# A change to a kernel

A Trainium2 kernel in raw Bass. Each change is traced through the code before it is run; then its result is given, and at the end why.

## The inputs

From the reference program:

~~~python
D_MODEL = 1024
BATCH = 1
SEQ = 256
DEPTH = 2
GRID_W = 64
CTX_LEN = 256
N_MIXERS = 2
N_A_LAYERS = (DEPTH + 1) // 2
N_B_LAYERS = DEPTH // 2
D_FF = 2816
N_MOD = 9
EPS = 1e-6
ROPE_BASE = 10000.0
Q_BLOCK = 128
NEG_INF = -1e30
A_HEADS = 8
A_HEAD_DIM = 64
A_V_DIM = 2 * A_HEAD_DIM
A_QKV_COLS = 3 * A_HEADS * A_V_DIM
A_WIDTH = A_HEADS * A_V_DIM
B_Q_HEADS = 16
B_KV_HEADS = 4
B_HEAD_DIM = 64
B_GROUP = B_Q_HEADS // B_KV_HEADS
B_QKV_COLS = (B_Q_HEADS + 2 * B_KV_HEADS) * B_HEAD_DIM
B_WIDTH = B_Q_HEADS * B_HEAD_DIM
WINDOW = 128
BAND_BLOCK = 128
N_BRANCH = 4
A_HEADS_2 = 4
A_HEAD_DIM_2 = 128
A_WIDTH_2 = A_HEADS_2 * A_HEAD_DIM_2
IDX_HEADS = 4
IDX_DIM = 64
TOPK_MAX = 256
CB_WIDTH = 512
CB_CONV = 31
CC_WIDTH = 512
CC_CONV = 3
SB_HEADS = 4
SB_HEAD_DIM = 128
SB_WIDTH = SB_HEADS * SB_HEAD_DIM
FFN_CONV = 3
ROPE_THETA = 500000.0
ROT_FRACTION_DIV = 4
BLOCK_Q = 128
NORM_EPS = 1e-6
N_IN = sum(SPLIT_SIZES)
_drawn_inputs = setup_inputs
def setup_inputs(seed=0):
    out = dict(first_inputs(seed))
    for name, value in second_inputs(seed + 1).items():
        if name != "x":
            out[name + "_2"] = value
    return out
def setup_inputs(seed=0):
    import zlib
    import numpy as np
    out = dict(_drawn_inputs(seed))
    spreads = {}
    factors = {'b_q_gain': 6.836,
     'b_k_gain': 6.495,
     'b_sink': 8.0,
     'g_qa_2': 7.305,
     'g_ka_2': 6.951,
     'g_kidx_2': 3.006,
     'cb_conv_b_2': 2.858,
     'cb_ln_b_2': 5.791}
    for name, (base, spread) in spreads.items():
        noise = np.random.default_rng([zlib.crc32(name.encode()), seed]).standard_normal(out[name].shape)
        drawn = base * np.exp(spread * noise) if base else spread * noise
        out[name] = __import__('jax').numpy.asarray(drawn.astype(out[name].dtype))
    for name, factor in factors.items():
        out[name] = (out[name] * factor).astype(out[name].dtype)
    return out
~~~

## The kernel

This version passes the check below. Parts that the changes do not touch are left out, as marked.

~~~python
import math
from collections import Counter
import numpy as np
import concourse.bass as bass
from concourse import mybir
from concourse.alu_op_type import AluOpType as ALU
F32 = mybir.dt.float32
F32R = mybir.dt.float32r
I32 = mybir.dt.int32
ACT = mybir.ActivationFunctionType
AX = mybir.AxisListType.X
P = 128
D = 1024
KC = D // P
SEQ = 256
CTX = 256
BOTH = SEQ + CTX
DEPTH = 2
D_FF = 2816
PARTS = (slice(0, SEQ), slice(SEQ, BOTH))
FC = D_FF // P
HALF = FC // 2
# ... lines 23 to 35 left out
CC_TAPS = 3
# ... lines 37 to 39 left out
RING = 3
# ... lines 41 to 132 left out
    def __init__(self, name, n, kc, cols, src, by, dmas=1, first=0):
        self.name, self.n, self.kc, self.cols, self.src, self.by = name, n, kc, cols, src, by
        self.dmas, self.first = dmas, first
class Unit:
    def __init__(self, run, j):
        self.run, self.j, self.at = run, j, run.first + j
        self.t0 = run.t0 + j
        self.slot = self.t0 % RING
        self.low = self.t0 % RAWS
        self.count = self.t0 + 1
        self.out = run.f0 + j + 1
def build(nc, x_t, vecs, consts, positions, cond_rows, ada_first, ada_t, pre_wi, pre_wo, post_wi, post_wo, a_w_qkv, a_w_o, b_w_qkv, b_w_o,
# ... lines 145 to 155 left out
    unit_done, hi_ready, lo_ready = (nc.alloc_semaphore(n) for n in ("unit_done", "hi_ready", "lo_ready"))
    stages, counts = [], {}
    units, psum_users, program, ada_units, chunks = [], [], [], [], []
    class Stage:
        def __init__(self, kind, run=None, N=SEQ, h=None, name=None, l=None, gate=None, gain=None, waits=(), x=None, ready=None,
                     after=None, mod=None, layer=None, which=None, wi=None, wo=None, dim=None, dest=None, ch0=0, rot=None, cos=None,
                     sin=None, tiles=None, items=(), scale=None, v=None, out=None, per=None,
                     pair=None, i=None, filler=None, steps=(), conv=None, next=None, early=0, runs=(), beside=(), late=(), pos=0, ahead=None):
            self.late, self.behind, self.angles, self.taps = late, None, None, None
            self.pos, self.select, self.centre, self.late_from = pos, None, None, None
            self.tail = stages[-1] if stages and stages[-1].kind == "heads" else None
            self.opens = stages[-1] if stages and stages[-1].kind == "norm" else None
            self.deferred, self.raw, self.again = None, False, None
            self.leads = None
            self.beside, self.ahead, self.follows, self.begun = beside, ahead, None, 0
            self.kind, self.run, self.N, self.h, self.name, self.l, self.x = kind, run, N, h, name, l, x
            self.gate, self.gain, self.waits, self.ready, self.after, self.mod = gate, gain, waits, ready, after, mod
            self.layer, self.which, self.wi, self.wo, self.pair = layer, which, wi, wo, pair
            self.dim, self.dest, self.ch0, self.rot, self.cos, self.sin = dim, dest, ch0, rot, cos, sin
            self.tiles, self.items, self.scale, self.v, self.i = tiles, items, scale, v, i
            self.out, self.per, self.filler, self.runs, self.steps, self.conv, self.next, self.early = out, per, filler, runs, steps, conv, next, early
            self.b = Counter(counts)
            if kind != "mods":
                stages.append(self)
        def takes(self, **events):
            for name, n in events.items():
                counts[name] = counts.get(name, 0) + n
            return self
    def add(run, filler=()):
        run.t0 = len(units)
        units.extend((run, j) for j in range(run.n))
        run.free = "psum_read_" + run.by
        run.f0 = counts.get(run.free, 0)
# ... lines 189 to 198 left out
        run = Run("ada", len(which) * PER_MOD, ADA_K, ADA_COLS, ada_src, None)
        run.t0 = 0
        ada_units.extend((run, j) for j in range(run.n))
# ... lines 202 to 216 left out
        return s.takes(ada_done=run.n, ada_rows=2 * len(which), ada_turned=len(which), mods_summed=len(which),
                       mods_ready=sum(w in (1, 2, 4, 7, 8) for w in which))
    def mods(layer, which):
        s = Stage("mods", layer=layer, which=which)
        s.first = len(chunks)
        s.steps = [(w, c) for w in which for c in range(KC)]
        chunks.extend((layer, w * KC + c) for w, c in s.steps)
        return s.takes(dot_done=2 * len(s.steps), mods_kept=len(which), mods_ready=sum(w in (1, 2, 4, 7, 8) for w in which))
    def share_of(filler, i, n):
        todo = [(a, k) for a in filler for k in range(len(a.steps))]
# ... lines 227 to 229 left out
    def statistics(N, after):
# ... lines 231 to 234 left out
        return s.takes(squares_ready=sums, square_added=sums, square_summed=len(s.parts), log_ready=len(s.parts),
                       rstd_ready=len(s.parts), lat_done=len(s.parts) - 1 and 2, lat_kept=len(s.parts) - 1 and 2)
    def norm(N, after, mod=None, gain=None, before="ffn_in", raw=False):
        st = statistics(N, after) if after is not None else None
        s = Stage("norm", N=N, after=after, mod=mod, gain=gain, next=before)
        s.parts, s.st, s.raw = PARTS if N == BOTH else (slice(0, N),), st, raw
        n = KC * len(s.parts)
        s.takes(h_lo=n, h_hi_act=n)
# ... lines 243 to 251 left out
        s.parts, raw.again = raw.parts, s
# ... lines 253 to 255 left out
    def ffn(N, wi, wo, gate, fills=((), (), (), ())):
        for half in range(2):
# ... lines 258 to 266 stand in the diff
        u = Stage("heads", i=sum(a.kind == "heads" for a in stages), run=add(run), name=name, N=N, dim=dim, dest=dest, ch0=ch0, rot=rot, cos=cos, sin=sin, gain=gain, h=norms[-1])
# ... lines 268 to 270 left out
        u.takes(head_tables=1 if gain else 0, head_kept=n, head_squares=n if dim else 0, head_sums=n if dim else 0,
                head_log=n if dim else 0, head_rstd=n if dim else 0, head_rotated=n, head_cos=n, head_summed=n, head_done=n)
# ... lines 273 to 275 left out
    def plan_layer0():
        first = statistics(BOTH, None)
        ada(range(0, 2)).first = first
        program.append(("begin", 0))
        norm(BOTH, None, mod=(0, 0))
        x = ffn(BOTH, pre_wi[0], pre_wo[0], (0, 2), fills=([(0, range(2, 4))], [(0, range(4, 5))], [(0, range(5, 8))], []))
        norm(BOTH, x, mod=(0, 1), before="heads")
# ... lines 283 to 289 left out
        s.takes(scores_ready=2 * NI, score_max=NI, neg_max=NI, probs_ready=2 * NI, prob_sums=NI,
                prob2_scaled=NI, attn_ready=NI, attn_turned=NI, turned_copied=NI, out_head=A_HEADS, out_kept=A_HEADS,
                lam_step=4, lam_exp=1, out_squares=A_HEADS, out_sums=A_HEADS, out_log=A_HEADS, out_rstd=A_HEADS, out_full=A_HEADS, out_hi=A_HEADS, out_ready=A_HEADS)
        run = add(Run("dwo", 4, KC, 2 * P, cols_of(a_w_o[0], 0, 2 * P), "dve"))
        x = Stage("proj", run=run, N=BOTH, gate=(0, 5), x="h", ready=("out_ready", s.b["out_ready"]))
        x.begun, s.before = KC - 1, x
        norm(BOTH, x, mod=(0, 2))
# ... lines 297 to 299 left out
        norm(BOTH, x, mod=(1, 0))
        x = ffn(BOTH, pre_wi[1], pre_wo[1], (1, 2), fills=([(1, range(5, 7))], [], [(1, range(7, 9))], []))
        norm(BOTH, x, mod=(1, 1), before="heads")
# ... lines 303 to 310 left out
        s.takes(s_tables=3, s_scores=n, s_max=n, s_neg=n, s_shift=n, s_probs=2 * n, s_sink=n, s_total=n,
                s_rcp=n, s_attn=2 * n, s_turned=2 * n, s_copied=2 * n, s_chunk=n // 2, s_hi=n // 2, s_out=n // 2)
        run = add(Run("gwo", 4, KC, 2 * P, cols_of(b_w_o[0], 0, 2 * P), "dve"))
        x = Stage("proj", run=run, N=SEQ, gate=(1, 5), x="h", ready=("s_out", s.b["s_out"]))
        norm(SEQ, x, mod=(1, 2))
        first = len(stages)
        x = ffn(SEQ, post_wi[1], post_wo[1], (1, 8))
        stages[first].angles = dict(step=counts.get("angle_step", 0), done=counts.get("angle_done", 0))
        counts.update(angle_step=4 * 8 + 3, angle_done=4)
        return x
    def plan_second(l, x):
# ... lines 322 to 327 left out
        g.opens, g.again = unscaled, again
        g.takes(glu_sig=4, glu_kept=2, conv_pad=1, conv_first=2 * CB_TAPS, conv_steps=CB_TAPS, conv_steps_product=CB_TAPS - 1)
# ... lines 330 to 333 left out
        c.takes(cc_gate=4, cc_pad=1, cc_steps=CC_TAPS, cc_steps_product=CC_TAPS - 1, cc_full=4, cc_hi=4, cc_out=4)
# ... lines 335 to 347 left out
        sel.takes(iw_turned=1, iw_kept=1, idx_scores=nt, idx_relu=2 * nt, idx_sum=nt * HEADS2, top_steps=nt * 22, sel_mask=nt)
# ... lines 349 to 352 left out
        def gates_of(i, first=0, n=4):
            return add(Run("gate", n, KC, 2 * P, cols_of(w, OFF["gate"] + i * D + first * 2 * P, 2 * P), "act", first=first))
        def branch_of(i, wo, first=0, n=4):
# ... lines 356 to 366 left out
        a.takes(s_scores=HEADS2, s_masked=HEADS2, s_max=HEADS2, s_neg=HEADS2, s_probs=nt * HEADS2, s_rcp=HEADS2, s_attn=nt * HEADS2,
                s_turned=HEADS2, s_copied=HEADS2, s_chunk=HEADS2, s_hi=HEADS2, s_out=HEADS2)
# ... lines 369 to 383 left out
        n.takes(ln_sum=1, ln_mean=1, ln_mid=4, ln_sq=4, ln_var=1, ln_log=1, ln_rstd=1, ln_out=4, ln_act=4, ln_hi=4, ob_out=4)
# ... lines 385 to 387 left out
        for st, per, at_most in ((g, 2, 4), (c, 2, 12), (q_heads, 1, 2), (v, 1, 2), (a, 1, 4), (ob_gates, 4, CB_TAPS)):
# ... lines 389 to 393 left out
        run = add(Run("merge", 4, KC, 2 * P, cols_of(w_merge[l], 0, 2 * P), "dve"))
        x = Stage("proj", run=run, N=SEQ, x="h", ready=("m_lo", m.b["m_lo"]))
        norm(SEQ, x, gain=f"g_ffn{l}", before="conv_in", raw=True)
# ... lines 397 to 405 stand in the diff
        x_at = plan_second(l, x_at)
    base = (nc.sbuf_base + 63) // 64 * 64
    at = [base]
    def place(name, shape, where=None, dt=F32):
        n = 1
        for d in shape:
            n *= d
        if where is None:
            where = at[0]
            at[0] += (n * 4 + 63) // 64 * 64
        t = nc.alloc_sbuf_tensor_at(name, [P, n], dt, offset=where)
        return t[:, :] if len(shape) == 1 else t[:, :].rearrange("p (a n) -> p a n", a=shape[0])
    raw = [place(f"raw{i}", (SLOT,)) for i in range(RAWS)]
    w_lo = [place(f"w_lo{i}", (SLOT,), base + i * SLOT * 4, F32R) for i in range(RAWS)]
    w_hi = [place(f"w_hi{i}", (SLOT,), dt=F32R) for i in range(RING)]
    chunk_at = at[0]
    chunk_w = [place(f"chunk_w{i}", (D,)) for i in range(2)]
# ... lines 423 to 429 stand in the diff
    stats = place("stats", (64,))
    pos_i = place("pos_i", (1, SEQ), chunk_at, I32)
    rot_gain = place("rot_gain", (2, P))
    ident_r = place("ident_r", (P,), chunk_at + SEQ * 4, F32R)
    band_r = place("band_r", (2 * SEQ,), chunk_at + SEQ * 4 + P * 4, F32R)
    arena = at[0]
# ... lines 436 to 442 stand in the diff
    branch = {n: tuple(over(f"{n}_{half}", 16 + 8 * i + 4 * k, (4, SEQ), F32R) for k, half in enumerate(("hi", "lo")))
              for i, n in enumerate(("oa", "ob", "oc", "od"))}
    cb_in, cb_sum = place("cb_in", (4, SEQ + CB_TAPS - 1), chunk_at), over("cb_sum", 28, (4, SEQ))
# ... lines 446 to 457 left out
    def tmp(name, at_kb, shape, dt=F32):
# ... lines 459 to 464 stand in the diff
    full = tmp("full", 14, (RING, BOTH))
    dot_t = [tmp(f"dot_t{i}", 14 + 4 * i, (D,)) for i in range(2)]
    probs, attn, attn_t = tmp("probs", 0, (4, BOTH)), tmp("attn", 8, (2, BOTH)), tmp("attn_t", 12, (2, BOTH))
# ... lines 468 to 477 left out
    cin = tmp("cin", 13, (RING, 2 * (SEQ + CC_TAPS - 1))).rearrange("p r (m n) -> p r m n", m=2)
# ... lines 479 to 482 left out
    ps = [nc.alloc_psum_tensor(f"ps{i}", [P, 2, 512], F32) for i in range(RING)]
    pm = nc.alloc_psum_tensor("pm", [P, 2, 512], F32)
    bank = [ps[i // 2][:, i % 2, :] for i in range(6)]
# ... lines 486 to 502 left out
    S = {name: nc.alloc_semaphore(name) for name in counts}
    pos_landed = nc.alloc_semaphore("pos_landed")
    x_landed, vec_landed, early_landed, con_landed, out_stored, cond_cleared, cond_ready, cond_landed, cond_all_ready = (
        nc.alloc_semaphore(n) for n in ("x_landed", "vec_landed", "early_landed", "con_landed", "out_stored", "cond_cleared",
# ... lines 507 to 509 left out
    for kind, n in program:
# ... lines 511 to 521 left out
    for i, (kind, n) in enumerate(whole_loads):
        per_slot[i % RAWS] += 16 * (units[n] if kind == "unit" else ada_units[n])[0].dmas
        landed.append(per_slot[i % RAWS])
    def sweep(eng, run, body):
        for j in range(run.n):
            body(Unit(run, j))
    def raw_of(kind, n):
        i = n if kind == "ada" else len(ada_units) + n
        return raw[i % RAWS], landed_sem[i % RAWS], landed[i]
# ... lines 531 to 533 left out
        run, j = units[t]
# ... lines 535 to 538 left out
    def values_of(name, k, cols):
        if name in VALUES:
            return VALUES[name][:, k, cols]
        at_col = SEQ + cols.start % SEQ
# ... lines 543 to 548 stand in the diff
        return tuple(t[:, chunk, 0:SEQ] for t in branch["oa"])
    def waits_of(eng, s):
        for name, count in s.waits:
            eng.wait_ge(S[name], count)
    block = nc.Block()
    with block:
        @block.sync
        def _(sp):
            sp.dma_start(vec_sb, vecs[:, :]).then_inc(vec_landed, 16)
            sp.dma_start(con_sb[:, 0:EARLY_CON], consts[:, 0:EARLY_CON]).then_inc(early_landed, 16)
            sp.dma_start(xs, x_t.rearrange("(c p) n -> p c n", p=P)).then_inc(x_landed, 16)
            for kind, n in loads:
                if kind == "chunk":
                    layer, at_f = chunks[n]
# ... lines 563 to 587 left out
        def _(pe):
            def open_unit(u, half=None):
                pe.wait_ge(lo_ready if half is None else half, u.count)
                if u.t0 >= RING:
                    free, count = psum_users[u.t0 - RING]
                    pe.wait_ge(S[free], count)
            def weights(buf, u, k, m0, width):
                at_k = k * u.run.cols + m0
                return buf[:, at_k:at_k + width]
            def products(u, x, tok, k, m, o=None):
                o = ps[u.slot][:, m, tok] if o is None else o
                hi = weights(w_hi[u.slot], u, k, m * P, P)
                x_hi, x_lo = x
# ... lines 601 to 606 stand in the diff
                    open_unit(u)
                first = ready is not None and u.j == 0
                blocks = range(run.cols // P)
                for k, m in [(k, m) for k in range(begun, run.kc) for m in blocks] if first else [(k, m) for m in blocks for k in range(run.kc)]:
                    if first and m == 0:
                        pe.wait_ge(S[ready[0]], ready[1] + k + 1)
                    last = products(u, x, slice(0, N), k, m)
                last.then_inc(unit_done, 1)
            def part(u, x, tok, ready=None, between=None):
                blocks = range(u.run.cols // P)
                for k in range(u.run.kc):
                    if ready is not None:
                        pe.wait_ge(S[ready[0]], ready[1] + k + 1)
# ... lines 620 to 624 left out
            def rounded_first(u, x, tok, between=None):
                blocks = range(u.run.cols // P)
# ... lines 627 to 640 left out
            def square_sums(st, p):
                tok = st.parts[p]
                per = 0 if st.after is None else st.after.run.cols // P
                pe.wait_ge(S["square_added"], st.b["square_added"] + KC + 2 * per * p)
                if p:
                    pe.wait_ge(S["log_ready"], st.b["log_ready"] + p)
                pe.matmul(pm[:, 0, tok], con("ones"), square_sum[:, tok], start=True, stop=True).then_inc(S["square_summed"], 1)
# ... lines 648 to 679 left out
            def opening(s, x):
# ... lines 681 to 686 left out
                if s.N == BOTH:
# ... lines 688 to 691 left out
                    part(u, x, PARTS[1], (name, count + KC)).then_inc(unit_done, 1)
                    part(v, x, PARTS[1]).then_inc(unit_done, 1)
                    return
                if norm.deferred is not None:
# ... lines 696 to 701 stand in the diff
                    part(u, x, PARTS[0], (name, count)).then_inc(unit_done, 1)
                    square_sums(norm.st, 0)
                    open_unit(v)
                    part(v, x, PARTS[0]).then_inc(unit_done, 1)
# ... lines 706 to 797 left out
            def dense_run(s):
                ready = s.h[:2] if s.again is not None else s.h if s.ready is None else s.ready
# ... lines 800 to 804 left out
                if s.again is not None:
                    x, start = (h_hi, h_lo), 3
                    third = Unit(s.run, 2)
                    open_unit(third)
                    part(third, x, PARTS[0], ready).then_inc(unit_done, 1)
# ... lines 810 to 836 stand in the diff
                ready = s.h[0], s.h[1] + (KC if N < s.h[2].N or N == BOTH else 0)
                if s.opens is not None:
# ... lines 839 to 846 left out
            def head_products(s, i):
                run, N, b = s.run, s.N, s.b
                nm = run.cols // P
                two = 2 * ((b["head_done"] + i) % 2)
# ... lines 851 to 1171 left out
        def _(act):
# ... lines 1173 to 1186 left out
            def split_ahead(u):
                split(next_split(u))
# ... lines 1189 to 1241 left out
            def rounded(s, p, c):
                tok, at_c = s.parts[p], p * KC + c
                act.wait_ge(S["h_scaled"], s.b["h_scaled"] + at_c + 1)
                src = full[:, c % RING, tok]
# ... lines 1246 to 1248 left out
                layer, which = s.mod
# ... lines 1250 to 1256 left out
            def norm(s):
# ... lines 1258 to 1263 left out
                        if (p, c) == (0, 1):
                            split(Unit(*units[1]))
# ... lines 1266 to 1273 stand in the diff
                whole = slice(0, s.N)
                for j in range(run.n - 1 if two else run.n):
                    split_ahead(Unit(run, j))
                    if j and norm.raw:
# ... lines 1278 to 1283 stand in the diff
                    squares(st, range(KC - per, KC), whole, run.free, run.f0 + run.n)
# ... lines 1285 to 1308 left out
                deviations(st, 1)
# ... lines 1310 to 1326 stand in the diff
            def heads(s):
# ... lines 1328 to 1331 left out
                for j in range(run.n):
                    u = Unit(run, j)
                    split_ahead(u)
                    act.wait_ge(unit_done, u.count)
# ... lines 1336 to 1338 left out
                    two = slice(2 * (g % 2), 2 * (g % 2) + nm)
# ... lines 1340 to 1457 left out
                def gate(n):
                    gate_out(*s.beside[n], beside_bank[n % 2], ACT.Identity)
# ... lines 1460 to 1513 left out
                def gate(u):
                    split_ahead(u)
                    act.wait_ge(unit_done, u.count)
                    if u.j >= RING:
                        act.wait_ge(S["glu_kept"], b["glu_kept"] + u.j - RING + 1)
                    nc.scalar.activation(sil[:, u.j % RING, 0:SEQ], ps[u.slot][:, 1, 0:SEQ], ACT.Sigmoid).then_inc(S["glu_sig"], 1)
# ... lines 1520 to 1583 left out
                def gate(n):
                    gate_out(*s.beside[n], beside_bank[n % 2], ACT.Identity)
# ... lines 1586 to 1669 left out
            def conv_in(s):
                b, run = s.b, s.run
                def keep(u):
                    if s.opens is None or u.j != 1:
                        split_ahead(u)
                    if s.opens is not None and u.j == 0:
# ... lines 1676 to 1684 stand in the diff
            todo = dict(ada=ada, statistics=statistics, norm=norm, ffn_in=ffn_in, heads=heads, values=values, diff=diff, soft=soft, pairs=pairs,
                        iw=iw, glu=glu, cc=cc, plain=plain, stick=stick, gates=gates,
                        conv_in=conv_in, proj=proj, branch=branch_splits)
            act.wait_ge(vec_landed, 16)
            act.wait_ge(cond_cleared, 1)
            nc.scalar.activation(cond[:, :, 0:2], vec("cond").rearrange("p (c s) -> p c s", s=2), ACT.Silu).then_inc(cond_ready, 1)
# ... lines 1691 to 1695 left out
        def _(dve):
# ... lines 1697 to 1704 left out
            def split_ahead(u):
                split(next_split(u))
# ... lines 1707 to 1718 left out
            def add_whole_branch(s, u):
                b, run = s.b, s.run
                dve.wait_ge(unit_done, u.count)
                for half in range(2):
                    two = slice(4 * u.j + 2 * half, 4 * u.j + 2 * half + 2)
                    at_g = s.pos % 2 * KC + 4 * u.j + 2 * half
                    ins = nc.vector.tensor_tensor(gated_t, gates_sb[:, at_g:at_g + 2, :],
# ... lines 1726 to 1795 left out
            def add_squares(st, chunks, tok, before):
                for n, c in enumerate(chunks):
                    dve.wait_ge(S["squares_ready"], st.b["squares_ready"] + before + n + 1)
                    if c:
                        dve.wait_ge(S["square_added"], st.b["square_added"] + before + n)
                        ins = nc.vector.tensor_tensor(square_sum[:, tok], square_sum[:, tok], sq[:, c % 4, tok], ALU.add)
# ... lines 1802 to 1821 left out
            def remainder(s, p, c):
# ... lines 1823 to 1825 left out
                if s.mod is None:
                    ins = nc.vector.tensor_tensor(h_lo[:, c, tok], src, hi, ALU.subtract)
                else:
                    shift = mod_sb[s.mod[0]][:, 3 * s.mod[1] * KC + c, p:p + 1]
                    ins = nc.vector.scalar_tensor_tensor(h_lo[:, c, tok], src, shift, hi, ALU.add, ALU.subtract)
# ... lines 1831 to 1845 left out
            def proj(s):
                run, norm = s.run, s.next
                per = run.cols // P
                if s.gate is not None:
                    if s.b["mods_kept"]:
                        dve.wait_ge(S["mods_kept"], s.b["mods_kept"] - sum(len(a.which) for a in s.filler or ()))
                    dve.wait_ge(S["mods_ready"], s.b["mods_ready"] - sum(w in (1, 2, 4, 7, 8) for a in s.filler or () for w in a.which))
                def add_on(u, toks):
                    if s.gate is None:
                        xc = xs[:, u.j * per:(u.j + 1) * per, 0:SEQ]
                        return nc.vector.tensor_tensor(xc, ps[u.slot][:, 0:per, 0:SEQ], xc, ALU.add)
                    layer, which = s.gate
                    for m in range(per):
                        c = u.j * per + m
                        for tok in toks:
                            st = tok.start // SEQ
                            o = ps[u.slot][:, m, tok] if len(toks) == s.N // SEQ else ps[u.slot][:, st, m * SEQ:(m + 1) * SEQ]
                            last = nc.vector.scalar_tensor_tensor(xs[:, c, tok], o,
# ... lines 1864 to 1871 stand in the diff
                        add_squares(norm.st, range((j - 1) * per, j * per), slice(0, s.N), (j - 1) * per)
                        if norm.raw:
                            raw_lows(j - 1)
                def raw_lows(j):
                    for c in range(j * per, (j + 1) * per):
                        dve.wait_ge(S["h_hi_act"], norm.b["h_hi_act"] + c + 1)
                        nc.vector.scalar_tensor_tensor(raw_lo[:, c, :], xs[:, c, 0:SEQ], vec(norm.gain, c), raw_hi[:, c, :].bitcast(F32),
                                                       ALU.mult, ALU.subtract).then_inc(S["h_lo"], 1)
                two = norm is not None and len(norm.parts) == 2
# ... lines 1881 to 1920 left out
                for c in range(KC + 2):
# ... lines 1922 to 1928 left out
                    if c == turn_last:
                        dve.wait_ge(unit_done, last.count)
# ... lines 1931 to 1935 left out
            def contexts(norm, start, end):
                if start == 0:
                    dve.wait_ge(S["rstd_ready"], norm.st.b["rstd_ready"] + 2)
                for c in range(start, end):
                    if c < KC:
# ... lines 1941 to 1946 stand in the diff
                    split_ahead(u)
                    if s.filler and u.j == 0:
# ... lines 1949 to 1957 stand in the diff
                        if u.j == 0:
                            dve.wait_ge(S["h_lo"], s.h[1] + KC * len(s.h[2].parts))
                        angle_steps(u.j)
                sweep(dve, run, gated)
            def heads(s):
# ... lines 1963 to 1969 left out
                for i in range(run.n):
# ... lines 1971 to 1976 left out
                    two = 2 * ((b["head_done"] + i) % 2)
# ... lines 1978 to 2020 left out
                def step(ins):
                    steps[0] += 1
                    ins.then_inc(S["lam_step"], 1)
                    dve.wait_ge(S["lam_step"], steps[0])
# ... lines 2025 to 2087 left out
                def step(count, ins):
                    ins.then_inc(S["angle_step"], 1)
                    dve.wait_ge(S["angle_step"], count)
# ... lines 2091 to 2254 left out
                def step(q, ins):
                    count[0] += 1
                    last[q] = count[0]
                    ins.then_inc(S["top_steps"], 1)
# ... lines 2259 to 2450 left out
            def conv_in(s):
                b, l, run = s.b, s.l, s.run
                pad = CC_TAPS - 1
# ... lines 2454 to 2469 stand in the diff
                        if w == 0:
                            ins = nc.vector.tensor_scalar(tap_t[:, r, :], x, wcol, None, ALU.mult)
                        else:
# ... lines 2473 to 2489 stand in the diff
            nc.vector.memset(cond, 0.0).then_inc(cond_cleared, 1)
            for s in stages:
                if s.kind in todo:
                    todo[s.kind](s)
        @block.gpsimd
# ... lines 2495 to 2500 stand in the diff
                    pool.wait_ge(S["act_hi"], u.j + (b["act_hi"] + 1))
                    o, hi = (t[:, bass.ds(u.j, 1), 0:N].rearrange("p c n -> p (c n)") for t in (act_lo, act_hi))
                    rest(o, sil[:, u.j % RING, 0:N], hi, "act_lo")
                sweep(pool, s.run, lows)
            def diff(s):
# ... lines 2506 to 2548 left out
            def layernorm(s):
# ... lines 2550 to 2553 left out
            def stick(s):
# ... lines 2555 to 2559 left out
                for pair in range(0, HEADS2, 2):
# ... lines 2561 to 2563 left out
                            pool.wait_ge(S["z_sums"], b["z_sums"] + h - 1)
                        mask(z_m[:, h % 2, :], z_l[:, h % 2, :], 0.0, "z_soft_m")
# ... lines 2566 to 2572 stand in the diff
INS = ["ffn_pre_wi", "ffn_pre_wo", "ffn_post_wi", "ffn_post_wo", "a_w_qkv", "a_w_o", "b_w_qkv", "b_w_o",
       "w_in_2", "w_oa_2", "w_ob_2", "w_oc_2", "w_od_2", "w_merge_2", "w_ffn_gate_2", "w_ffn_up_2", "w_ffn_down_2"]
# ... lines 2575 to 2626 left out
~~~

## The check

Each version is built for the chip and then run in the instruction-level simulator with its race detector on. The run must end, and the outputs must be finite and agree with the reference within bounds. A version can fail by a data race, a semaphore race, a deadlock, NaN or inf, wrong values, a read of memory that it has not written, or a refusal by the build. The simulator fills memory that was never written with NaN and refuses most reads of bytes that still belong to an earlier tile.

## Change 1, to the kernel above

~~~diff
--- before.py
+++ after.py
@@ -258,9 +258,13 @@
             filler = [mods(layer, which) for layer, which in fills[2 * half]]
             wi_run = add(Run("wi", HALF, KC, 2 * P, two_of(wi, half * HALF * P, wi, D_FF + half * HALF * P), "dve", 2), filler)
             first = Stage("ffn_in", N=N, run=wi_run, h=norms[-1], filler=filler).takes(silu_ready=HALF, act_hi=HALF, act_lo=HALF)
+            if N == SEQ:
+                n = HALF - (2 if first.opens is not None else 0)
+                first.takes(gated=n, side_kept=n)
             filler = [mods(layer, which) for layer, which in fills[2 * half + 1]]
             wo_run = add(Run("wo", KC, HALF, P, cols_of(wo, 0, P, half * HALF, HALF), "dve"), filler)
             last = Stage("proj", run=wo_run, N=N, gate=gate, x="act", ready=("act_lo", first.b["act_lo"]), filler=filler)
+            last.takes(**(dict(side_added=KC, side_kept=KC) if N == SEQ else {}))
         return last
     def head_units(run, N, dim, dest, ch0, rot, cos, sin, gain, name=None):
         shared = stages[-1] if stages[-1].kind == "norm" else None
@@ -397,9 +401,9 @@
         for half in range(2):
             wi_run = add(Run("wi", HALF, KC, 2 * P, two_of(w_gate[l], half * HALF * P, w_up[l], half * HALF * P), "dve", 2))
             f = Stage("conv_in", run=wi_run, l=l, i=half, h=norms[-1], x="raw")
-            f.takes(cin_pad=1, gated=HALF, tap0=HALF, tap1=HALF, tap2=HALF, silu_ready=HALF, act_hi=HALF, act_lo=HALF)
+            f.takes(side_kept=HALF, cin_pad=1, cin_scaled=HALF, gated=HALF, tap0=HALF, tap1=HALF, tap2=HALF, silu_ready=HALF, act_hi=HALF, act_lo=HALF)
             wo_run = add(Run("wd", KC, HALF, P, cols_of(w_down[l], 0, P, half * HALF, HALF), "dve"))
-            x = Stage("proj", run=wo_run, N=SEQ, x="act", ready=("act_lo", f.b["act_lo"]))
+            x = Stage("proj", run=wo_run, N=SEQ, x="act", ready=("act_lo", f.b["act_lo"])).takes(side_added=KC, side_kept=KC)
         return x
     x_at = plan_layer1(plan_layer0())
     for l in range(DEPTH):
@@ -423,7 +427,8 @@
     cond_all = place("cond_all", (2, D))
     xs = place("xs", (KC, BOTH))
     h_at = at[0]
-    h_hi, h_lo = place("h_hi", (KC, BOTH), dt=F32R), place("h_lo", (KC, BOTH), dt=F32R)
+    h_both = place("h_both", (2 * KC, BOTH), dt=F32R)
+    h_hi, h_lo = h_both[:, 0:KC, :], h_both[:, KC:2 * KC, :]
     vec_sb, con_sb = place("vec_sb", (N_VEC,)), place("con_sb", (N_CON,))
     mod_sb = [place(f"mod_sb{i}", (MODC, 2)) for i in range(DEPTH)]
     cond = place("cond", (KC, 32))
@@ -436,7 +441,8 @@
     ARENA = 48 * 1024
     def over(name, at_kb, shape, dt=F32):
         return place(name, shape, arena + int(at_kb * 1024), dt)
-    act_hi, act_lo = over("act_hi", 0, (HALF, BOTH), F32R), over("act_lo", 22, (HALF, BOTH), F32R)
+    act_both = over("act_both", 0, (2 * HALF, BOTH), F32R)
+    act_hi, act_lo = act_both[:, 0:HALF, :], act_both[:, HALF:2 * HALF, :]
     qk, v_lat = over("qk", 0, (2 * KC, BOTH)), over("v_lat", 32, (4, D))
     gq, gk, gv = over("gq", 0, (KC, SEQ)), over("gk", 8, (2, BOTH)), over("gv", 16, (4, B_KV_HEADS * HD))
     gates_sb = over("gates_sb", 0, (2 * KC, SEQ))
@@ -459,6 +465,7 @@
         return place(name, shape, temp + int(at_kb * 1024), dt)
     sq, rstd, scaled = tmp("sq", 0, (4, BOTH)), tmp("rstd", 8, (BOTH,)), tmp("scaled", 10, (2, BOTH))
     sil = tmp("sil", 0, (RING, BOTH))
+    side_t = tmp("side_t", 20, (2, SEQ))
     square_sum = scaled[:, 0, :]
     kept, hr, rope_t = tmp("kept", 8, (4, BOTH)), tmp("hr", 16, (2, BOTH)), tmp("rope_t", 20, (2, SEQ))
     rows = tmp("rows", 18, (D,))
@@ -543,6 +550,15 @@
         return xs[:, XS_VALUES[name] + 2 * k + cols.start // SEQ, at_col:at_col + cols.stop - cols.start]
     def x_of(s):
         return dict(h=(h_hi, h_lo), raw=(raw_hi, raw_lo), act=(act_hi, act_lo), **branch)[s.x or "h"]
+    def both_of(s):
+        t = act_both if s.x == "act" else h_both[:, :, SEQ:BOTH] if s.x == "raw" else h_both
+        return t.rearrange("p (s k) n -> p s k n", s=2)
+    def paired(s, j):
+        if s.N != SEQ:
+            return False
+        return s.kind == "conv_in" or s.kind == "proj" and s.x == "act" or s.kind == "ffn_in" and (s.opens is None or j >= 2)
+    def paired_before(s, j):
+        return sum(paired(s, i) for i in range(j))
     def dest_of(s, ch):
         return BUF[s.dest][:, s.ch0 + ch, :]
     def oa_of(chunk):
@@ -601,6 +617,21 @@
                 pe.matmul(o, hi, x_hi[:, k, tok], start=k == 0, stop=False)
                 pe.matmul(o, hi, x_lo[:, k, tok], start=False, stop=False)
                 return pe.matmul(o, weights(w_lo[u.low], u, k, m * P, P), x_hi[:, k, tok], start=False, stop=k == u.run.kc - 1)
+            def pair_products(u, both, k, m):
+                first, last = k == 0, k == u.run.kc - 1
+                pe.matmul(ps[u.slot][:, m, :].rearrange("p (s n) -> p s n", s=2), weights(w_hi[u.slot], u, k, m * P, P),
+                          both[:, :, k, 0:SEQ], start=first, stop=False)
+                return pe.matmul(ps[u.slot][:, m, 0:SEQ], weights(w_lo[u.low], u, k, m * P, P), both[:, 0, k, 0:SEQ],
+                                 start=False, stop=last)
+            def pair_dense(u, both, ready=None):
+                run, blocks = u.run, range(u.run.cols // P)
+                open_unit(u)
+                first = ready is not None and u.j == 0
+                for k, m in [(k, m) for k in range(run.kc) for m in blocks] if first else [(k, m) for m in blocks for k in range(run.kc)]:
+                    if first and m == 0:
+                        pe.wait_ge(S[ready[0]], ready[1] + k + 1)
+                    last = pair_products(u, both, k, m)
+                last.then_inc(unit_done, 1)
             def dense(u, N, x, ready=None, begun=0):
                 run = u.run
                 if not begun:
@@ -696,6 +727,11 @@
                     open_unit(u)
                     part(u, x, PARTS[0], (name, count)).then_inc(unit_done, 1)
                     rounded_first(v, x, PARTS[0], (1, norm.st, 1)).then_inc(unit_done, 1)
+                    return
+                if norm.raw and s.kind == "conv_in":
+                    pair_dense(u, both_of(s), (name, count))
+                    square_sums(norm.st, 0)
+                    pair_dense(v, both_of(s))
                     return
                 open_unit(u)
                 if norm.raw:
@@ -810,27 +846,30 @@
                 if s.next is not None and len(s.next.parts) == 2:
                     end -= 2
                 if s.x == "act" and s.N == SEQ:
-                    shared_last(s, x, ready)
+                    shared_last(s, ready)
                     start = 2
                 for j in range(start, end):
-                    dense(Unit(s.run, j), s.N, x, ready, s.begun if not j else 0)
+                    if paired(s, j):
+                        pair_dense(Unit(s.run, j), both_of(s), ready)
+                    else:
+                        dense(Unit(s.run, j), s.N, x, ready, s.begun if not j else 0)
                 if end < s.run.n:
                     ending(s, x)
                 elif s.next is not None and not s.next.raw:
                     keep_awake(8)
                     square_sums(s.next.st, 0)
                     keep_awake(10)
-            def shared_last(s, x, ready):
-                two, last = (Unit(s.run, 0), Unit(s.run, 1)), s.run.kc - 1
+            def shared_last(s, ready):
+                both, two, last = both_of(s), (Unit(s.run, 0), Unit(s.run, 1)), s.run.kc - 1
                 for u in two:
                     open_unit(u)
                     for k in range(last):
                         if u.j == 0:
                             pe.wait_ge(S[ready[0]], ready[1] + k + 1)
-                        products(u, x, PARTS[0], k, 0)
+                        pair_products(u, both, k, 0)
                 pe.wait_ge(S[ready[0]], ready[1] + last + 1)
                 for u in two:
-                    products(u, x, PARTS[0], last, 0).then_inc(unit_done, 1)
+                    pair_products(u, both, last, 0).then_inc(unit_done, 1)
             def heads(s):
                 run, N = s.run, s.N
                 pe.wait_ge(con_landed, 16)
@@ -1266,8 +1305,15 @@
                 next_table(s)
             def proj(s):
                 run, norm = s.run, s.next
+                def side(u):
+                    if paired(s, u.j):
+                        if u.j >= 2:
+                            act.wait_ge(S[run.free], u.out - 2)
+                        keep_side(s, u, side_t[:, u.j % 2:u.j % 2 + 1, :])
                 if norm is None:
-                    sweep(act, run, split_ahead)
+                    for j in range(run.n):
+                        split_ahead(Unit(run, j))
+                        side(Unit(run, j))
                     return
                 st, per = norm.st, run.cols // P
                 two = len(norm.parts) == 2
@@ -1278,6 +1324,7 @@
                         raw_highs(norm, range((j - 1) * per, j * per), run.free, run.f0 + j)
                     if j:
                         squares(st, range((j - 1) * per, j * per), whole, run.free, run.f0 + j)
+                    side(Unit(run, j))
                 nc.scalar.preload_act_table_set(LOG_EXP)
                 if norm.raw:
                     raw_highs(norm, range(KC - per, KC), run.free, run.f0 + run.n)
@@ -1310,17 +1357,25 @@
                 for c in range(KC):
                     rounded(norm, 1, c)
                 next_table(norm)
+            def keep_side(s, u, o):
+                act.wait_ge(unit_done, u.count)
+                nc.scalar.copy(o, ps[u.slot][:, 0:u.run.cols // P, SEQ:BOTH]).then_inc(S["side_kept"], 1)
             def ffn_in(s):
                 N, b, run = s.N, s.b, s.run
                 def silu(u):
                     split_ahead(u)
                     if u.t0 == 0:
                         all_conditions()
-                    act.wait_ge(unit_done, u.count)
                     if u.j >= RING:
                         act.wait_ge(S["act_lo"], u.j + (b["act_lo"] + 1 - RING))
-                    nc.scalar.activation(sil[:, u.j % RING, 0:N], ps[u.slot][:, 0, 0:N],
-                                         ACT.Silu).then_inc(S["silu_ready"], 1)
+                    if paired(s, u.j):
+                        keep_side(s, u, sil[:, u.j % RING, :].rearrange("p (m n) -> p m n", m=2))
+                        act.wait_ge(S[run.free], u.out)
+                        src = sil[:, u.j % RING, 0:N]
+                    else:
+                        act.wait_ge(unit_done, u.count)
+                        src = ps[u.slot][:, 0, 0:N]
+                    nc.scalar.activation(sil[:, u.j % RING, 0:N], src, ACT.Silu).then_inc(S["silu_ready"], 1)
                     if s.angles is not None:
                         sines(u.j)
                 sweep(act, run, silu)
@@ -1676,9 +1731,12 @@
                         deviations(s.opens.st, 0)
                         nc.scalar.preload_act_table(ACT.Silu)
                         split_ahead(Unit(run, 1))
+                    r = u.j % RING
+                    if u.j >= RING:
+                        act.wait_ge(S["gated"], u.j + (b["gated"] + 1 - RING))
+                    keep_side(s, u, cin[:, r, :, CC_TAPS - 1:])
                     if u.j >= RING:
                         act.wait_ge(S["act_lo"], u.j + (b["act_lo"] + 1 - RING))
-                    r = u.j % RING
                     act.wait_ge(S["tap2"], u.j + (b["tap2"] + 1))
                     nc.scalar.activation(sil[:, r, 0:SEQ], tap_t[:, r, :], ACT.Silu).then_inc(S["silu_ready"], 1)
                 sweep(act, run, keep)
@@ -1864,8 +1922,20 @@
                                                                   mod_sb[layer][:, which * KC + c, st:st + 1], xs[:, c, tok],
                                                                   ALU.mult, ALU.add)
                     return last
+                def add_side(u, o):
+                    xc = xs[:, u.j, 0:SEQ]
+                    if s.gate is None:
+                        return nc.vector.tensor_tensor(xc, o, xc, ALU.add)
+                    layer, which = s.gate
+                    return nc.vector.scalar_tensor_tensor(xc, o, mod_sb[layer][:, which * KC + u.j, 0:1], xc, ALU.mult, ALU.add)
                 def whole(u):
                     dve.wait_ge(unit_done, u.count)
+                    if paired(s, u.j):
+                        add_side(u, ps[u.slot][:, 0, 0:SEQ]).then_inc(S["side_added"], 1)
+                        dve.wait_ge(S["side_added"], s.b["side_added"] + u.j + 1)
+                        dve.wait_ge(S["side_kept"], s.b["side_kept"] + u.j + 1)
+                        add_side(u, side_t[:, u.j % 2, :]).then_inc(S[run.free], 1)
+                        return
                     add_on(u, PARTS[:s.N // SEQ]).then_inc(S[run.free], 1)
                 def earlier(j):
                     if norm is not None and j:
@@ -1941,6 +2011,9 @@
                         scale(norm, 1, c)
                     if c >= 2:
                         remainder(norm, 1, c - 2)
+            def sum_sides(s, u, o):
+                dve.wait_ge(S["side_kept"], s.b["side_kept"] + paired_before(s, u.j) + 1)
+                return nc.vector.tensor_tensor(o, ps[u.slot][:, :, 0:SEQ], o, ALU.add)
             def ffn_in(s):
                 N, b, run = s.N, s.b, s.run
                 def gated(u):
@@ -1949,9 +2022,15 @@
                         dve.wait_ge(S["h_lo"], s.h[1] + KC * len(s.h[2].parts))
                     fill(s, u.j, run.n)
                     r = u.j % RING
-                    dve.wait_ge(S["silu_ready"], u.j + (b["silu_ready"] + 1))
-                    nc.vector.tensor_tensor(sil[:, r, 0:N], sil[:, r, 0:N], ps[u.slot][:, 1, 0:N], ALU.mult).then_inc(S[run.free], 1)
-                    dve.wait_ge(S[run.free], u.out)
+                    if paired(s, u.j):
+                        sum_sides(s, u, sil[:, r, :].rearrange("p (m n) -> p m n", m=2)).then_inc(S[run.free], 1)
+                        dve.wait_ge(S["silu_ready"], u.j + (b["silu_ready"] + 1))
+                        nc.vector.tensor_tensor(sil[:, r, 0:N], sil[:, r, 0:N], sil[:, r, SEQ:BOTH], ALU.mult).then_inc(S["gated"], 1)
+                        dve.wait_ge(S["gated"], b["gated"] + paired_before(s, u.j) + 1)
+                    else:
+                        dve.wait_ge(S["silu_ready"], u.j + (b["silu_ready"] + 1))
+                        nc.vector.tensor_tensor(sil[:, r, 0:N], sil[:, r, 0:N], ps[u.slot][:, 1, 0:N], ALU.mult).then_inc(S[run.free], 1)
+                        dve.wait_ge(S[run.free], u.out)
                     nc.vector.tensor_copy(act_hi[:, bass.ds(u.j, 1), 0:N].rearrange("p c n -> p (c n)"),
                                           sil[:, r, 0:N]).then_inc(S["act_hi"], 1)
                     if s.angles is not None:
@@ -2454,16 +2533,17 @@
                 nc.vector.memset(cin[:, :, 0, 0:pad], 0.0).then_inc(S["cin_pad"], 1)
                 dve.wait_ge(S["cin_pad"], b["cin_pad"] + 1)
                 o = VEC[f"ffn_w{l}"][0] + s.i * HALF * CC_TAPS
+                def summed(u):
+                    sum_sides(s, u, cin[:, u.j % RING, :, pad:]).then_inc(S[run.free], 1)
+                def gate(u):
+                    r = u.j % RING
+                    dve.wait_ge(S["silu_ready"], u.j + (b["silu_ready"] + 1))
+                    nc.vector.tensor_tensor(sil[:, r, 0:SEQ], sil[:, r, 0:SEQ], cin[:, r, 1, pad:], ALU.mult).then_inc(S["gated"], 1)
+                    dve.wait_ge(S["gated"], u.j + (b["gated"] + 1))
+                    nc.vector.tensor_copy(act_hi[:, u.j, 0:SEQ], sil[:, r, 0:SEQ]).then_inc(S["act_hi"], 1)
                 def taps(u):
-                    if u.j == 0:
-                        split_ahead(u)
                     r = u.j % RING
-                    if s.opens is not None and u.j == 0:
-                        dve.wait_ge(S["rstd_ready"], s.opens.st.b["rstd_ready"] + 1)
-                    dve.wait_ge(unit_done, u.count)
-                    nc.vector.tensor_tensor(cin[:, r, :, pad:], ps[u.slot][:, :, 0:SEQ], rstd[:, 0:SEQ].unsqueeze(1).broadcast_to([P, 2, SEQ]),
-                                            ALU.mult).then_inc(S[run.free], 1)
-                    dve.wait_ge(S[run.free], u.out)
+                    dve.wait_ge(S["cin_scaled"], u.j + (b["cin_scaled"] + 1))
                     for w in range(CC_TAPS):
                         wcol = vec_sb[:, bass.ds(u.j * CC_TAPS + (o + w), 1)]
                         x = cin[:, r, 0, w:w + SEQ]
@@ -2473,17 +2553,19 @@
                             dve.wait_ge(S[f"tap{w - 1}"], u.j + (b[f"tap{w - 1}"] + 1))
                             ins = nc.vector.scalar_tensor_tensor(tap_t[:, r, :], x, wcol, tap_t[:, r, :], ALU.mult, ALU.add)
                         ins.then_inc(S[f"tap{w}"], 1)
+                def step(u):
+                    if u.j == 0:
+                        split_ahead(u)
+                    if u.j:
+                        gate(Unit(run, u.j - 1))
+                    summed(u)
                     if s.opens is not None and u.j == 0:
                         split_ahead(Unit(run, 1))
                     elif u.j > (s.opens is not None):
                         split_ahead(u)
-                    dve.wait_ge(S["silu_ready"], u.j + (b["silu_ready"] + 1))
-                    nc.vector.tensor_tensor(sil[:, r, 0:SEQ], sil[:, r, 0:SEQ], cin[:, r, 1, pad:],
-                                            ALU.mult).then_inc(S["gated"], 1)
-                    dve.wait_ge(S["gated"], u.j + (b["gated"] + 1))
-                    nc.vector.tensor_copy(act_hi[:, bass.ds(u.j, 1), 0:SEQ].rearrange("p c n -> p (c n)"),
-                                          sil[:, r, 0:SEQ]).then_inc(S["act_hi"], 1)
-                sweep(dve, run, taps)
+                    taps(u)
+                sweep(dve, run, step)
+                gate(Unit(run, run.n - 1))
             todo = dict(ada=ada, statistics=statistics, norm=norm, ffn_in=ffn_in, proj=proj, heads=heads, diff=diff, soft=soft, pairs=pairs,
                         select=select, glu=glu, cc=cc, stick=stick, branch=branch_out, conv_in=conv_in, values=splits_only,
                         iw=iw, plain=splits_only, gates=gates)
@@ -2495,6 +2577,22 @@
         def _(pool):
             def rest(o, whole, hi, signal):
                 nc.gpsimd.tensor_tensor(o, whole, hi.bitcast(F32), ALU.subtract).then_inc(S[signal], 1)
+            def conv_in(s):
+                b, run = s.b, s.run
+                def scaled(u):
+                    if s.opens is not None and u.j == 0:
+                        pool.wait_ge(S["rstd_ready"], s.opens.st.b["rstd_ready"] + 1)
+                    pool.wait_ge(S[run.free], u.out)
+                    x = cin[:, u.j % RING, :, CC_TAPS - 1:]
+                    nc.gpsimd.tensor_tensor(x, x, rstd[:, 0:SEQ].unsqueeze(1).broadcast_to([P, 2, SEQ]), ALU.mult).then_inc(S["cin_scaled"], 1)
+                def low(u):
+                    pool.wait_ge(S["act_hi"], u.j + (b["act_hi"] + 1))
+                    rest(act_lo[:, u.j, 0:SEQ], sil[:, u.j % RING, 0:SEQ], act_hi[:, u.j, 0:SEQ], "act_lo")
+                for j in range(run.n):
+                    scaled(Unit(run, j))
+                    if j:
+                        low(Unit(run, j - 1))
+                low(Unit(run, run.n - 1))
             def act_lows(s):
                 N, b = s.N, s.b
                 def lows(u):
@@ -2566,7 +2664,7 @@
                     for h in (pair, pair + 1):
                         pool.wait_ge(S["z_arg"], b["z_arg"] + h + 1)
                         mask(z_e[:, h % 2, :], z_e[:, h % 2, :], NEG, "z_arg_m")
-            todo = dict(ffn_in=act_lows, conv_in=act_lows, diff=diff, glu=glu, cc=cc, stick=stick, layernorm=layernorm)
+            todo = dict(ffn_in=act_lows, conv_in=conv_in, diff=diff, glu=glu, cc=cc, stick=stick, layernorm=layernorm)
             for s in stages:
                 if s.kind in todo:
                     todo[s.kind](s)
~~~

### Trace

1. Hunks in order.
- `ffn`: for N=256 `gated`, `side_kept` (11, or 9 with `opens`); projection `side_added=8`, `side_kept=8`. `conv_in`: `side_kept=11`, `cin_scaled=11`; its projection 8 and 8.
- `h_both`, `act_both` replace hi/lo pairs; `side_t` at temp 20 KB; `both_of`, `paired`, `paired_before`.
- PE: `pair_products`, `pair_dense`, raw opening, dense loop, `shared_last`.
- ACT: `side` in `proj`, `keep_side`, paired `silu`, `conv_in` copy into `cin`.
- DVE: `add_side`, `sum_sides`, paired `gated`, reordered `conv_in`.
- Pool: new `conv_in` with `scaled` and `low`.

2. Layout. `act_both` is 22*512*4 = 45056 bytes, so lo starts at 22 KB, as `over("act_lo", 22, ...)` did. `h_both` is 32768 bytes, the two former 16384-byte places back to back. Only `side_t`, 2048 bytes, is new, and it lies inside the temporary area.

3. Does the wide matmul have a legal shape and right sums? Moving `both[:, :, k, 0:SEQ]` is [128, 2, 256], 512 columns; the output is one 2 KiB bank. At k=0 `start=first` covers all 512 columns; then w_lo by x_hi adds into 0:256. Later k values add to both halves. Columns 256:512 hold w_hi by x_lo, so half plus half is the former three-product sum. The upper half never gets `stop=True`; the Trainium skill's PSUM page says `last_mm` has no observable effect. Sums agree. The definition of `raw_hi`/`raw_lo` is left out, so the slice `h_both[:, :, SEQ:BOTH]` cannot be compared with it.

4. PE waits. `pair_dense` opens every unit and for j=0 waits `ready[1] + k + 1`. The raw opening runs u with `(name, count)`, `square_sums`, then v, which opens itself. `shared_last` waits for k=0..9 on unit 0, then for k=10. No activation wait was lost.

5. `ffn_in`, paired j=2. ACT: `unit_done`, copy of the upper halves into `sil[:, 2, :]`, `side_kept` 1. DVE waits `b + paired_before(2) + 1` = b+1, adds the lower halves and increments `run.free`. ACT waits `u.out`, applies Silu to 0:256. DVE waits `silu_ready`, multiplies by 256:512, waits `gated` b+1. At j=10 the counts are 9 and 9, matching `HALF - 2`. For j=3 the overwrite of `sil[0]` follows `act_lo` for unit 0. DVE reads PSUM only after ACT's copy completed, and PE reuses the slot only after DVE. Ordered.

6. `conv_in`, could the new order lock up? j=0: ACT finishes `deviations`, splits and `keep_side`; DVE sums; Pool waits `rstd_ready`, then `run.free`, scales; DVE taps wait `cin_scaled`; ACT waits `tap2`, Silu. j=1: ACT copies unit 1 after Silu 0; DVE runs `gate(0)`, then `summed(1)`; Pool scales 1, then `low(0)`. j=3: ACT waits `gated` for unit 0 before overwriting `cin[0]`, which DVE issued in step 1. The last gate and low stand after the loops (j=10). Each wait points to an earlier point of the chain; the bodies of `split` are left out.

7. `conv_in` memory. The removed DVE wait on `rstd_ready` moved to Pool, which now reads `rstd`. Pool touches `cin`, `rstd`, `sil`, activations, all SBUF. `cin` occupies 13 KB plus 6192 bytes, below `side_t`. The pad columns are written by DVE with `cin_pad` awaited; ACT writes only from column 2. `tap_t[r]` is rewritten after DVE waited for the Silu of unit j-3 in `gate`. Consistent.

8. `side_t` in `proj`. ACT at j≥2 waits `u.out - 2` = f0+j-1, so unit j-2's second add has read that half. At j=2 that is f0+1. DVE waits `side_kept` b+j+1. j=7 gives b+8, matching `side_kept=KC`. The xs read-after-write between the two adds has the `side_added` wait. With a norm, ACT's squares of j-1 need `run.free` f0+j, whose side copy was issued a trip before; no cycle. Earlier uses of bytes 20 to 22 KB by `dot_t[1]` belong to fills, absent from the N=256 stage; the angle buffers are left out.

9. Who reads the projection's bank, and in what order? The run has `P` columns, so its whole result is block m=0: `ps[u.slot][:, 0, :]`, 512 fp32, exactly one bank. ACT: `act.wait_ge(unit_done, u.count)`, then reads `ps[u.slot][:, 0:1, SEQ:BOTH]`. DVE: `dve.wait_ge(unit_done, u.count)`, then reads `ps[u.slot][:, 0, 0:SEQ]`. The `side_kept` wait stands after that first `add_side`. For j=0 both are released by the same `unit_done` increment. ACT does not wait for `side_added`; its j≥2 wait concerns unit j-2 only.

10. Are disjoint columns enough? The Trainium skill's PSUM page says two different engines on one bank and quadrant collide, ScalarE reads against VectorE reads included, disjoint columns too, with wrong data mostly returned. All four quadrants are shared here. The previous projection had only DVE on this bank. In steps 5 and 6 `sum_sides` waits for `side_kept` first; the projection's first add has no such line. Nothing orders the pair in any of the eight units.

11. Forecast: the arithmetic, counts and buffer reuse hold. The only fault found is the unordered ACT and DVE access to one PSUM bank in the paired projections. Both engines are released together, so overlap is likely. Doubt remains whether a read against a read is reported by the race detector; if not, the version would probably pass. The expected failure is a PSUM bank conflict.

Verdict before the run: it fails with a data race (chance of passing: 45 in 100).

### Result

The version failed with a data race.

~~~text
PsumBankConflict: PSUM bank conflict (core 0): Activation READ(ps1) and the earlier DVE READ(ps1) both use PSUM bank 2, partitions 0-31, and nothing orders them: the earlier instruction is DVE instruction #1403 and engine Activation is only synchronized with DVE instructions through #1401.
Prior Instruction I-25470 : DVE TensorScalarPtr wait:S[unit_done]>=152 out=[dt.float32@xs_63_set:[[4096, 128], [1, 256]]] in=[dt.float32@ps1_set:[[1024, 128], [1, 256]], dt.float32@mod_sb1_68_set+128:[[144, 128], [1, 1]], dt.float32@xs_63_set:[[4096, 128], [1, 256]]] op0=AluOpType.mult reverse0=False op1=AluOpType.add reverse1=False apply_transpose=False is_tensor_scalar_addr=False is_scalar_tensor_tensor=True is_tensor_tensor_scan=False negate_second_output=False  update:S[side_added]++1
Current Instruction I-20685 : ACT TensorCopy wait:S[unit_done]>=152 out=[dt.float32@side_t_107_set:[[512, 128], [1, 256]]] in=[dt.float32@ps1_set+256:[[1024, 128], [1, 256]]]  update:S[side_kept]++1
~~~

## Trying a fix

Steps 9 and 10 found this: `ps1` bank 2, partitions 0-31, is read by DVE #1403 and Activation's copy, both on `unit_done` 152, with Activation ordered only through #1401. The `side_kept` wait must precede the first `add_side`; `sum_sides` already has that order.

~~~diff
--- before.py
+++ after.py
@@ -1932,7 +1932,7 @@
                     dve.wait_ge(unit_done, u.count)
                     if paired(s, u.j):
+                        dve.wait_ge(S["side_kept"], s.b["side_kept"] + u.j + 1)
                         add_side(u, ps[u.slot][:, 0, 0:SEQ]).then_inc(S["side_added"], 1)
                         dve.wait_ge(S["side_added"], s.b["side_added"] + u.j + 1)
-                        dve.wait_ge(S["side_kept"], s.b["side_kept"] + u.j + 1)
                         add_side(u, side_t[:, u.j % 2, :]).then_inc(S[run.free], 1)
                         return
~~~

DVE touches the bank only after Activation's copy has completed, and PE reuses the slot only after the second add. The wait was already needed before that add and nothing else waits for `side_added`, so no cycle appears and every count stays the same. Remaining doubt lies in later stages that the first run never reached: the raw operand slice, the reordered `conv_in`, and left-out buffers near `side_t`. A pass is likely. Chance of passing: 82 in 100.

The patched version passed the check.

The run confirms the cause and settles, for the simulator, the forecast's doubts about the raw slice, the reordered `conv_in` and the buffers near `side_t`; the patched version was not run on a chip. The patch cures the fault. It gives up only the overlap of DVE's first add with ACT's copy; the paired matmuls and the split evacuation stay. The printed lines show no other place to mend.

## Why change 1 failed

The rule is the Trainium skill's PSUM page: two different engines on one bank and quadrant need an order, read against read and disjoint columns included. Before the change, `add_on` on DVE alone evacuated the projection's result, so `unit_done` before it and `run.free` after it were enough. On a chip, reads that overlap would raise an error and mostly return wrong data; not run.

The trace in hindsight. The verdict and the forecast's named fault were right. Steps 9 and 10 decided it. The first result settles step 11's doubt: a read against a read is reported. The message proves unit 0 of one projection alone; for the other seven, step 10's "in any of the eight units" rests on the printed waits, with the `split` and `squares` bodies and the end of DVE's `proj` left out. Step 8 left the angle buffers open, step 3 the place of `raw_hi`/`raw_lo`, and step 6 the `split` bodies; the patched version passed with all of these unchanged, so none hid a second fault that the check reports.

To carry over. When a change gives a second engine part of a PSUM bank to evacuate, check that waits order every access of the one engine to that bank and quadrant against every access of the other, even for reads of disjoint columns released by the same matmul semaphore.
